# A change to a kernel

A Trainium2 kernel in raw Bass. Each change is traced through the code before it is run; then its result is given, and at the end why.

## The inputs

From the reference program:

~~~python
D_MODEL = 1024
BATCH = 1
SEQ = 512
DEPTH = 1
N_MIXERS = 3
HEAD_DIM = 64
N_HEADS = D_MODEL // HEAD_DIM
Q_DIM = N_HEADS * HEAD_DIM
Q_BLOCK = 128
ALIBI_MAX = 8.0
NORM_EPS = 1e-6
NEG_BIG = -1e30
FORCE_SCORE = 1e4
NSA_KV_HEADS = 4
NSA_GROUP = N_HEADS // NSA_KV_HEADS
NSA_KV_DIM = NSA_KV_HEADS * HEAD_DIM
CMP_BLOCK = 32
CMP_STRIDE = 16
CMP_HIDDEN = 256
SEL_BLOCK = 64
N_SELECT = 16
NSA_WINDOW = 512
NSA_IN = Q_DIM + 6 * NSA_KV_DIM + 3 * N_HEADS
SWA_KV_HEADS = 2
SWA_GROUP = N_HEADS // SWA_KV_HEADS
SWA_KV_DIM = SWA_KV_HEADS * HEAD_DIM
SWA_WINDOW = 128
SWA_IN = Q_DIM + 2 * SWA_KV_DIM
FOX_HEADS = N_HEADS
FOX_IN = 3 * Q_DIM + FOX_HEADS
D_FF = 2816
CONV_WIDTH = 3
N_NSA_LAYERS = (DEPTH - 0 + N_MIXERS - 1) // N_MIXERS
N_SWA_LAYERS = (DEPTH - 1 + N_MIXERS - 1) // N_MIXERS
N_FOX_LAYERS = (DEPTH - 2 + N_MIXERS - 1) // N_MIXERS
kernel_name = 'hybrid_nsa_swa_fox_convglu'
_drawn_inputs = setup_inputs
def setup_inputs(seed: int = 0) -> dict:
    key = jax.random.key(seed)
    k = jax.random.split(key, 20)
    def dense(kk, shape, fan_in):
        return jax.random.normal(kk, shape, jnp.float32) * fan_in ** -0.5
    def gain(kk, shape):
        return 1.0 + 0.05 * jax.random.normal(kk, shape, jnp.float32)
    return {
        'x': jax.random.normal(k[0], (BATCH, SEQ, D_MODEL), jnp.float32),
        'attn_norm': gain(k[1], (DEPTH, D_MODEL)),
        'mlp_norm': gain(k[2], (DEPTH, D_MODEL)),
        'final_norm': gain(k[3], (D_MODEL,)),
        'nsa_w_in': dense(k[4], (N_NSA_LAYERS, D_MODEL, NSA_IN), D_MODEL),
        'nsa_cmp_pos': 0.1 * jax.random.normal(k[5], (N_NSA_LAYERS, 2, CMP_BLOCK, HEAD_DIM), jnp.float32),
        'nsa_cmp_w1': dense(k[6], (N_NSA_LAYERS, 2, CMP_BLOCK * HEAD_DIM, CMP_HIDDEN), CMP_BLOCK * HEAD_DIM),
        'nsa_cmp_w2': dense(k[7], (N_NSA_LAYERS, 2, CMP_HIDDEN, HEAD_DIM), CMP_HIDDEN),
        'nsa_w_out': dense(k[8], (N_NSA_LAYERS, Q_DIM, D_MODEL), Q_DIM),
        'swa_w_in': dense(k[9], (N_SWA_LAYERS, D_MODEL, SWA_IN), D_MODEL),
        'swa_sinks': 0.5 * jax.random.normal(k[10], (N_SWA_LAYERS, N_HEADS), jnp.float32),
        'swa_w_out': dense(k[11], (N_SWA_LAYERS, Q_DIM, D_MODEL), Q_DIM),
        'fox_w_in': dense(k[12], (N_FOX_LAYERS, D_MODEL, FOX_IN), D_MODEL),
        'fox_f_bias': jax.random.uniform(k[13], (N_FOX_LAYERS, FOX_HEADS), jnp.float32, minval=2.0, maxval=5.0),
        'fox_w_out': dense(k[14], (N_FOX_LAYERS, Q_DIM, D_MODEL), Q_DIM),
        'mlp_w_up': dense(k[15], (DEPTH, D_MODEL, 2 * D_FF), D_MODEL),
        'mlp_conv_w': dense(k[16], (DEPTH, CONV_WIDTH, 2 * D_FF), CONV_WIDTH),
        'mlp_conv_b': 0.02 * jax.random.normal(k[17], (DEPTH, 2 * D_FF), jnp.float32),
        'mlp_w_down': dense(k[18], (DEPTH, D_FF, D_MODEL), D_FF),
    }
def setup_inputs(seed=0):
    import zlib
    import numpy as np
    out = dict(_drawn_inputs(seed))
    spreads = {}
    factors = {'mlp_conv_b': 4.121}
    for name, (base, spread) in spreads.items():
        noise = np.random.default_rng([zlib.crc32(name.encode()), seed]).standard_normal(out[name].shape)
        drawn = base * np.exp(spread * noise) if base else spread * noise
        out[name] = __import__('jax').numpy.asarray(drawn.astype(out[name].dtype))
    for name, factor in factors.items():
        out[name] = (out[name] * factor).astype(out[name].dtype)
    return out
~~~

## The kernel

This version passes the check below. Parts that the changes do not touch are left out, as marked.

~~~python
from contextlib import ExitStack
import concourse.bass as bass
from concourse import mybir
F32 = mybir.dt.float32
F32R = mybir.dt.float32r
ALU = mybir.AluOpType
ACT = mybir.ActivationFunctionType
AX = mybir.AxisListType.X
P = 128
T = 512
D = 1024
TB = T // P
KT = D // P
HD = 64
HEADS = D // HD
GROUPS = 4
R = HEADS // GROUPS
KV = GROUPS * HD
COL_KC, COL_VC, COL_KS, COL_VS, COL_KW, COL_VW, COL_GATE = (D + n * KV for n in range(7))
W_IN = COL_GATE + 3 * HEADS
COL_GATE_TILE = W_IN - P
GATE_ROW = P - 3 * HEADS
CMP, STRIDE = 32, 16
NC = T // STRIDE
TP = T + CMP // 2
CJ = CMP * HD // P
HID = 256
FF = 2816
FT = FF // P
EPS = 1e-6
SCALE = HD ** -0.5
MASKED = 1e32
GELU_C = 0.7978845608028654
SLOPE_STEP = 2.0 ** (-8.0 * R / HEADS)
RING = 4
N_GATE = 0
N_CMP = 1
N_FIRST = [N_CMP + GROUPS]
# ... lines 39 to 42 left out
N_GRP = N_CMP + GROUPS + 2 * CJ // RING
N_OUT = N_GRP + 4 * GROUPS
N_UP = N_OUT + KT
N_DOWN = N_UP + 2 * FT
N_END = N_DOWN + FT
UNITS = 2 * TB + 1
SCORE_UNITS = [[(0, 1)], [(0, 2)], [(0, 3)], [(0, 0), (1, 0)], [(1, 1)], [(1, 2)], [(1, 3)], 'compressed', None]
SCORED = len(SCORE_UNITS) - 1
U_WIN, U_CMP = 3, 7
STEPS = R * UNITS
AHEAD = 14
BEHIND = 3
W_HID = {-14: (0, 6), -13: (6, 9), -12: (9, 11), -11: (11, 13), -10: (13, 16)}
W_Q = {-9: (0, 2), -8: (2, 4), -7: (4, 6), -6: (6, 8)}
W_V = {-5: (0, 3), -4: (3, 6), -3: (6, 8)}
W_KC, W_GELU, W_GT = -13, -9, -5
TURN = BEHIND + 1
SC_RING, TR_RING, PT_RING = 2, 3, 4
PROJECT = [(4, 6), (12, 6), (22, 6), (30, 6)]
V_POS, V_CB = 0, 2 * CJ
V_A = V_CB + 2 * FT
V_CW = V_A
N_CONST = 11
def slot(n):
    return (n + 3) % RING
def slopes():
    return [2.0 ** (-8.0 * (r + 1) / HEADS) for r in range(R)]
def group_tile(G, i):
    return N_FIRST[i] if first_group(G) else N_GRP + i + RING * G
def first_group(G):
    return isinstance(G, int) and G == 0
def poff(i):
    return P * i * (i + 1) // 2
# ... lines 76 to 80 left out
def build(nc, x, attn_norm, mlp_norm, final_norm, nsa_w_in, cmp_pos, cmp_w1, cmp_w2, nsa_w_out, mlp_w_up, conv_w, conv_b, mlp_w_down, out):
    ctx = ExitStack()
    w_in, w_out, w_up, w_down = (w[0] for w in (nsa_w_in, nsa_w_out, mlp_w_up, mlp_w_down))
    with ctx:
# ... lines 85 to 96 left out
        def sem(name):
            return ctx.enter_context(nc.semaphore(name))
# ... lines 99 to 118 left out
        def region(specs, at=base):
            made = []
            for name, shape, dt in specs:
                t, at = sb(name, shape, dt, at=at)
                made.append(t)
            return made
# ... lines 125 to 129 left out
            ("gel", [P, 2, HID], F32), ("gel2", [P, 2, HID], F32),
            ("gTr", [P, GROUPS, 2, TB, NC], F32), ("w2d", [P, 2, 2, HD], F32), ("w2v", [P, 2, HD], F32),
            ("blk", [P, 2, CJ, GROUPS, NC], F32)], at=base + 3 * P * 4 + TB * D * 4)
        (qq, kk_h, kk_l, vv, vvc, prob, pt_h, pt_l, otmp, osum, oT_h, oT_l, sc_c, pbd, vT, mn, mn_c, sums, rs) = region([
            ("qq", [P, R, T], F32R), ("kk_h", [P, 2, T], F32R), ("kk_l", [P, 2, T], F32R),
            ("vv", [P, 2, TB, 2, HD], F32R), ("vvc", [P, 2, HD], F32R), ("prob", [P, 2, 2, poff(TB)], F32),
            ("pt_h", [P, PT_RING, T], F32R), ("pt_l", [P, PT_RING, T], F32R), ("otmp", [P, T], F32), ("osum", [P, 2, T], F32),
            ("oT_h", [P, KT, T], F32R), ("oT_l", [P, KT, T], F32R),
            ("sc_c", [P, 2, TB, NC], F32), ("pbd", [P, 2, TB, TB, NC], F32), ("vT", [P, T], F32),
            ("mn", [P, 2, 2 * TB], F32), ("mn_c", [P, 2, TB], F32), ("sums", [P, 2, 3, TB], F32), ("rs", [P, 2, 3, TB], F32)])
        aT_h, aT_l, conv, th, act, fgain, mgain = region([
            ("aT_h", [P, FT, T], F32R), ("aT_l", [P, FT, T], F32R),
            ("conv", [P, RING, T], F32), ("th", [P, 2, T], F32), ("act", [P, 2, T], F32), ("fgain", [P, D], F32), ("mgain", [P, D], F32)],
# ... lines 143 to 145 left out
        bank = [ctx.enter_context(nc.psum_tensor(f"bank{n}", [P, 512], F32)) for n in range(8)]
        pj = bank[0:2]
# ... lines 148 to 150 left out
        def kv_bank(G):
            return pj[1] if first_group(G) else pj[0]
# ... lines 153 to 157 left out
        again_in, mgain_in, fgain_in = sem("again_in"), sem("mgain_in"), sem("fgain_in")
# ... lines 159 to 161 left out
        wh_done, wl_done, tile_done = sem("wh_done"), sem("wl_done"), sem("tile_done")
        sq_done, mean_done, rstd_done, xn_done = sem("sq_done"), sem("mean_done"), sem("rstd_done"), sem("xn_done")
        vecT_ready, vec_done = sem("vecT_ready"), sem("vec_done")
        xT_ready, hT_h_done, hT_done = sem("xT_ready"), sem("hT_h_done"), sem("hT_done")
        pj_evac = sem("pj_evac")
        glT_done, gateT_ready, gate_tanh, gates_done = sem("glT_done"), sem("gateT_ready"), sem("gate_tanh"), sem("gates_done")
        c_copied = sem("c_copied")
        blks_done, blkh_done, blk_done = sem("blks_done"), sem("blkh_done"), sem("blk_done")
        gel_step, gel_tanh, gelT_ready, gT_done = sem("gel_step"), sem("gel_tanh"), sem("gelT_ready"), sem("gT_done")
        cmp_ready, kkch_done, cmp_done = sem("cmp_ready"), sem("kkch_done"), sem("cmp_done")
        bias_done, pbd_clear = sem("bias_done"), sem("pbd_clear")
        kvh_done, vT_done, gel_mid = sem("kvh_done"), sem("vT_done"), sem("gel_mid")
        vvc_done = sem("vvc_done")
        qh_done = sem("qh_done")
        scores_ready, masked, exp_done = sem("scores_ready"), sem("masked"), sem("exp_done")
        c_min, c_shifted, c_exp, c_sum = sem("c_min"), sem("c_shifted"), sem("c_exp"), sem("c_sum")
        recip_done, rs_done, p_scaled, diag_done = sem("recip_done"), sem("rs_done"), sem("p_scaled"), sem("diag_done")
# ... lines 179 to 186 left out
        C_MASKED = SC_RING
        C_TR = 2 * UNITS
        C_PT = TR_RING
        C_AV = PT_RING
        C_O = 2
        C_CONV = RING
        C_AH = 2
# ... lines 194 to 257 left out
        def _(pool):
# ... lines 259 to 289 left out
            def low(n, more=None):
                s = slot(n)
                pool.wait_ge(wh_done, n + 1 if more is None else n + 1 + RING * more)
                g.tensor_tensor(wl[:, s, :], raw[:, s, :], wh[:, s, :].bitcast(F32), ALU.subtract).then_inc(wl_done, 1)
            def scale(X, par, b):
                pool.wait_ge(rs_done, 3 * X + 1 + b)
                pool.sem_inc(scale_begun, 1)
                for i in range(TB):
                    p = prob[:, par, b, poff(i):poff(i) + (i + 1) * P]
                    g.tensor_scalar(p, p, rs[:, par, 1 + b, i:i + 1], 1.0, ALU.mult, ALU.mult).then_inc(p_scaled, 1)
            def scale_head(X, par):
                scale(X, par, 0)
                scale(X, par, 1)
            for t in range(TB):
                rms(0, t)
            low(N_GATE)
            for n in range(N_CMP, N_GRP + 2 * RING - 1):
                low(n)
            scale_head(0, 0)
            low(N_GRP + 2 * RING - 1)
            with pool.Fori(0, GROUPS - 1) as i:
                for r in range(R):
                    scale_head(R * i + r + 1, (r + 1) % 2)
                    low(N_GRP + 2 * RING + r, i)
            for r in range(R - 1):
                scale_head(R * (GROUPS - 1) + r + 1, (r + 1) % 2)
            for n in range(N_OUT + RING, N_UP):
                low(n)
            for t in range(TB):
                if t == TB - 1:
# ... lines 320 to 331 left out
        def _(act_):
            a = nc.scalar
            def high(n, more=None):
                s = slot(n)
                stream_wait(act_, n, more)
                if n >= RING:
                    act_.wait_ge(tile_done, n - RING + 1 if more is None else n - RING + 1 + RING * more)
                a.activation(wh[:, s, :], raw[:, s, :], ACT.Copy).then_inc(wh_done, 1)
# ... lines 340 to 348 left out
            for e in range(2):
                a.dma_start(w2d[:, :, e, :], cmp_w2[0, 0].rearrange("(h p) d -> p h d", p=P)).then_inc(w2_in, 16)
            a.dma_start(w2v[:, :, :], cmp_w2[0, 1].rearrange("(h p) d -> p h d", p=P)).then_inc(w2_in, 16)
            a.dma_start(mgain[:, :], mlp_norm.broadcast_to([P, D])).then_inc(mgain_in, 16)
            a.dma_start(fgain[:, :], final_norm.rearrange("(a d) -> a d", a=1).broadcast_to([P, D])).then_inc(fgain_in, 16)
            def square(which, t, junk):
                a.activation(junk, xs[:, t, :], ACT.Square, accum_out=sumsq[:, which, t:t + 1]).then_inc(sq_done, 1)
            def hT_high(which, t):
                for h in range(2):
                    act_.wait_ge(xT_ready, 2 * TB * which + 2 * t + h + 1)
                    a.activation(hT_h[:, 4 * h:4 * h + 4, t * P:(t + 1) * P], bank[2 * t + h][:, :].rearrange("p (k c) -> p k c", c=P), ACT.Copy)\
                        .then_inc(hT_h_done, 1)
# ... lines 361 to 391 left out
            def gelu_tanh(c):
                act_.wait_ge(gel_step, 4 * c + 3)
                a.activation(gel2[:, c, :], gel2[:, c, :], ACT.Tanh, scale=GELU_C).then_inc(gel_tanh, 1)
# ... lines 395 to 408 left out
            def pt_high(G, w):
                n = unit_cols(w)
                act_.wait_ge(tr_ready, STEPS * G + w + 1 + C_TR)
                act_.wait_ge(av_done, STEPS * G + w + 1)
                a.activation(pt_h[:, w % PT_RING, 0:n], tr[w % TR_RING][:, 0:n], ACT.Copy).then_inc(pth_done, 1)
            def o_copy(G, r):
                half = (r % 2) * HD
                act_.wait_ge(av_done, STEPS * G + UNITS * (r + 1) + C_AV)
                a.activation(otmp[half:half + HD, :], ob[r % 2][HD:P, :], ACT.Copy).then_inc(o_copied, 1)
            def o_high(G, r):
                half = (r % 2) * HD
                act_.wait_ge(o_summed, R * G + r + 1 + C_O)
                a.activation(oT_h[half:half + HD, bass.ds(2 * G + r // 2, 1), :], osum[half:half + HD, r % 2:r % 2 + 1, :], ACT.Copy)\
                    .then_inc(oh_done, 1)
            def q_high(G, q):
                act_.wait_ge(tile_done, group_tile(G, 2 * q) + 1)
                for e in range(2):
                    rows_ = slice(HD * e, HD * e + HD)
                    a.activation(qq[rows_, 2 * q + e, :], pj[0][rows_, :], ACT.Copy, scale=-SCALE).then_inc(qh_done, 1)
            def k_high(G, b):
                act_.wait_ge(tile_done, group_tile(G, 1) + 1)
                for half in (b, 1 - b):
                    a.activation(kk_h[HD * half:HD * half + HD, b, :], kv_bank(G)[HD * b:HD * b + HD, :], ACT.Copy).then_inc(kvh_done, 1)
            def v_copy(G):
                act_.wait_ge(tile_done, group_tile(G, 3) + 1)
                a.activation(vT[:, :], kv_bank(G)[:, :], ACT.Copy).then_inc(vT_done, 1)
            def v_high(G, b):
                act_.wait_ge(gateT_ready, G + 2)
                if b == 1:
                    act_.wait_ge(pj_evac, 6 * G + 5 + GROUPS)
                a.activation(vv[:, b, :, 0, :], kv_bank(G)[:, :].rearrange("p (t b d) -> p b t d", t=TB, b=2)[:, b, :, :], ACT.Copy).then_inc(kvh_done, 1)
            def steps(G, first, last, project_next):
                for w in range(first, last):
                    r, u = divmod(w, UNITS)
                    if w > BEHIND and u == BEHIND:
                        o_copy(G, r - 1)
                    if 0 <= w and (project_next or w < STEPS):
                        pt_high(G, w)
                    if 0 <= w + AHEAD - 1 and (project_next or w + AHEAD - 1 < STEPS):
                        exp_unit(G, w + AHEAD - 1)
                    if w > BEHIND and u == BEHIND:
                        o_high(G, r - 1)
                    for q in range(CJ // RING):
                        if w - 1 in W_HID and W_HID[w - 1][0] < RING * (q + 1) <= W_HID[w - 1][1]:
                            high(N_W1[1] + q + RING)
                    if w == W_KC + 1:
                        act_.wait_ge(cmp_ready, 1)
                        a.activation(kkc_h[:, :, :].rearrange("p g n -> p (g n)"), bank[6][:, 0:GROUPS * NC], ACT.Copy).then_inc(kkch_done, 1)
                    if w == W_GELU:
                        gelu_tanh(1)
                    if w == -5:
                        high(N_FIRST[2] + RING)
                        q_high(0, 1)
                    if w == -2:
                        v_copy(0)
                        high(N_FIRST[3] + RING)
                    if w in (-1, 0):
                        v_high(0, w + 1)
                    if not project_next:
                        continue
                    if w == 10:
                        act_.wait_ge(scores_ready, SCORED * (R * G + 2))
                        q_high(G + 1, 0)
                        high(N_GRP + 2 * RING, G)
                    if w == 18:
                        act_.wait_ge(scores_ready, SCORED * (R * G + 3) + U_WIN + 1)
                        k_high(G + 1, 0)
                        high(N_GRP + 2 * RING + 1, G)
                    if w == 20:
                        act_.wait_ge(scores_ready, SCORED * (R * G + 3) + U_CMP)
                        k_high(G + 1, 1)
                    if w == 28:
                        act_.wait_ge(scores_ready, SCORED * (R * G + 4))
                        q_high(G + 1, 1)
                        high(N_GRP + 2 * RING + 2, G)
                    if w == 36:
                        v_copy(G + 1)
                        high(N_GRP + 2 * RING + 3, G)
                    if w == 37:
                        act_.wait_ge(av_done, STEPS * G + STEPS - UNITS + TB + C_AV)
                        v_high(G + 1, 0)
                    if w == 38:
                        act_.wait_ge(av_done, STEPS * G + STEPS - 1 + C_AV)
                        v_high(G + 1, 1)
            high(N_FIRST[0] + RING)
            q_high(0, 0)
            for n in range(N_W1[0] + RING, N_W1[0] + RING + CJ // RING):
                high(n)
            gelu_tanh(0)
            high(N_FIRST[1] + RING)
            k_high(0, 0)
            k_high(0, 1)
            steps(0, -AHEAD, TURN, True)
            with act_.Fori(0, GROUPS - 1) as G:
                steps(G, TURN, STEPS + TURN, True)
            steps(GROUPS - 1, TURN, STEPS + TURN, False)
            for n in range(N_OUT + RING, N_UP):
                high(n)
            for t in range(TB):
                if t == TB - 1:
# ... lines 509 to 544 left out
        def _(dve):
# ... lines 546 to 608 left out
            def gelu(c):
                x_, y_ = gel[:, c, :], gel2[:, c, :]
                dve.wait_ge(tile_done, N_W1[c] + CJ // RING)
                v_.tensor_copy(x_, hid[c][:, 0:HID]).then_inc(gel_step, 1)
                dve.wait_ge(gel_step, 4 * c + 1)
                v_.tensor_tensor(y_, x_, x_, ALU.mult).then_inc(gel_step, 1)
                dve.wait_ge(gel_step, 4 * c + 2)
                v_.tensor_scalar(y_, y_, 0.044715, 1.0, ALU.mult, ALU.add).then_inc(gel_mid, 1)
                dve.wait_ge(gel_mid, 2 * c + 1)
                v_.tensor_tensor(y_, y_, x_, ALU.mult).then_inc(gel_step, 1)
            def gelu_end(c):
                x_, y_ = gel[:, c, :], gel2[:, c, :]
                dve.wait_ge(gel_tanh, c + 1)
                v_.tensor_scalar(y_, y_, 0.5, 0.5, ALU.mult, ALU.add).then_inc(gel_mid, 1)
                dve.wait_ge(gel_mid, 2 * c + 2)
                v_.tensor_tensor(x_, y_, x_, ALU.mult).then_inc(gel_step, 1)
# ... lines 625 to 662 left out
            def diagonal(G, r):
                par = r % 2
                X = R * G + r
# ... lines 666 to 669 left out
            def pt_low(G, w):
                n = unit_cols(w)
                dve.wait_ge(pth_done, STEPS * G + w + 1)
                s = w % PT_RING
                v_.tensor_tensor(pt_l[:, s, 0:n], tr[w % TR_RING][:, 0:n], pt_h[:, s, 0:n].bitcast(F32), ALU.subtract).then_inc(pt_done, 1)
            def o_sum(G, r):
                half = (r % 2) * HD
                dve.wait_ge(o_copied, R * G + r + 1)
                v_.tensor_tensor(osum[half:half + HD, r % 2, :], ob[r % 2][0:HD, :], otmp[half:half + HD, :], ALU.add).then_inc(o_summed, 1)
            def o_low(G, r):
                half = (r % 2) * HD
                dve.wait_ge(oh_done, R * G + r + 1)
                dst = (slice(half, half + HD), bass.ds(2 * G + r // 2, 1), slice(None))
                v_.tensor_tensor(oT_l[dst], osum[half:half + HD, r % 2:r % 2 + 1, :], oT_h[dst].bitcast(F32), ALU.subtract).then_inc(oT_done, 1)
            def q_low(G, q):
                for e in range(2):
                    rows_, other = slice(HD * e, HD * e + HD), slice(HD - HD * e, P - HD * e)
                    dve.wait_ge(qh_done, 4 * G + 2 * q + e + 1)
                    m = v_.scalar_tensor_tensor(qq[other, 2 * q + e, :], pj[0][rows_, :], -SCALE, qq[rows_, 2 * q + e, :].bitcast(F32),
                                                ALU.mult, ALU.subtract)
                m.then_inc(pj_evac, 1)
            def k_low(G, b):
                same, other = slice(HD * b, HD * b + HD), slice(HD - HD * b, P - HD * b)
                dve.wait_ge(kvh_done, 6 * G + 2 * b + 2)
                for dst in (same, other):
                    m = v_.tensor_tensor(kk_l[dst, b, :], kv_bank(G)[same, :], kk_h[same, b, :].bitcast(F32), ALU.subtract)
                m.then_inc(pj_evac, 1)
            def v_low(G, b):
                dve.wait_ge(kvh_done, 6 * G + 5 + b)
                v_.tensor_tensor(vv[:, b, :, 1, :], kv_bank(G)[:, :].rearrange("p (t b d) -> p b t d", t=TB, b=2)[:, b, :, :],
                                 vv[:, b, :, 0, :].bitcast(F32), ALU.subtract).then_inc(pj_evac, 1)
            def vc_split(G):
                v_.tensor_copy(vvc[:, 0:1, :], vvc_all[:, bass.ds(G, 1), :]).then_inc(vvc_done, 1)
                dve.wait_ge(vvc_done, 2 * G + 1)
                v_.tensor_tensor(vvc[:, 1:2, :], vvc_all[:, bass.ds(G, 1), :], vvc[:, 0:1, :].bitcast(F32), ALU.subtract).then_inc(vvc_done, 1)
            def steps(G, first, last, project_next):
                for w in range(first, last):
                    r, u = divmod(w, UNITS)
                    if w > BEHIND and u == BEHIND:
                        o_sum(G, r - 1)
                    if project_next or w + AHEAD < STEPS:
                        mask_unit(G, w + AHEAD)
                    if 0 <= w and (project_next or w < STEPS):
                        pt_low(G, w)
                    if w > BEHIND and u == BEHIND:
                        o_low(G, r - 1)
                    for before, what in ((8, 1), (4, 2), (3, 0), (2, None)):
                        X, rest = divmod(w + before, UNITS)
                        if rest == 0 and X >= 0 and (project_next or X < R):
                            row_scales(G, X, what) if what is not None else diagonal(G, X)
                    if w == W_KC + 1:
                        dve.wait_ge(kkch_done, 1)
                        v_.tensor_tensor(kkc_l[:, :, :].rearrange("p g n -> p (g n)"), bank[6][:, 0:nb],
                                         kkc_h[:, :, :].rearrange("p g n -> p (g n)").bitcast(F32), ALU.subtract).then_inc(cmp_done, 1)
                    if w == W_GELU:
                        gelu(1)
                    if w == W_GELU + 2:
                        gelu_end(1)
                    if w == W_GT + 1:
                        dve.wait_ge(gelT_ready, 2)
                        for rep in range(TB):
                            v_.tensor_copy(gTr[:, :, :, rep, :], bank[5][:, 0:2 * nb].rearrange("p (a g n) -> p g a n", a=2, g=GROUPS))\
                                .then_inc(gT_done, 1)
                    if w == -5:
                        q_low(0, 1)
                    if w in (-1, 0):
                        v_low(0, w + 1)
                    if w == 1:
                        dve.wait_ge(cmp_ready, 2)
                        v_.tensor_copy(vvc_all[:, :, :], bank[7][:, 0:GROUPS * HD].rearrange("p (g d) -> p g d", g=GROUPS)).then_inc(cmp_done, 1)
                        dve.wait_ge(cmp_done, 2)
                        vc_split(0)
                    if not project_next:
                        continue
                    if w == 10:
                        q_low(G + 1, 0)
                    if w == 18:
                        k_low(G + 1, 0)
                    if w == 20:
                        k_low(G + 1, 1)
                    if w == 28:
                        q_low(G + 1, 1)
                    if w in (37, 38):
                        v_low(G + 1, w - 37)
                    if w == STEPS + BEHIND:
                        dve.wait_ge(av_done, STEPS * G + STEPS + C_AV)
                        vc_split(G + 1)
            q_low(0, 0)
            gelu(0)
            gelu_end(0)
            v_.memset(pbd[:, :, :, :, :].rearrange("p a b c n -> p (a b c n)"), 0.0).then_inc(pbd_clear, 1)
            k_low(0, 0)
            k_low(0, 1)
# ... lines 763 to 815 left out
        def _(pe):
# ... lines 817 to 827 left out
            def project(n, dst, more=None, k0=0, k1=KT):
                if k0 == 0:
                    tile_ready(n, more)
                s = slot(n)
                for k in range(k0, k1):
                    c = slice(k * P, (k + 1) * P)
                    t_.matmul(dst[:, :], wh[:, s, c], hT_h[:, k, :], start=(k == 0), stop=False)
                    t_.matmul(dst[:, :], wh[:, s, c], hT_l[:, k, :], start=False, stop=False)
                    m = t_.matmul(dst[:, :], wl[:, s, c], hT_h[:, k, :], start=False, stop=(k == KT - 1))
                if k1 == KT:
                    m.then_inc(tile_done, 1)
# ... lines 839 to 872 left out
            def gelu_T(c):
                pe.wait_ge(gel_step, 4 * c + 4)
                for h in range(2):
                    m = t_.transpose(bank[4 + c][:, h * nb:h * nb + nb], gel[:, c, h * P:(h + 1) * P], ident[:, :])
                m.then_inc(gelT_ready, 1)
            def second(c):
                pe.wait_ge(gT_done, TB * c + 1)
                pe.wait_ge(w2_in, 48)
                if c == 0:
                    for h in range(2):
                        m = t_.matmul(bank[6][:, 0:nb], w2d[:, h, :, :].rearrange("p e d -> p (e d)"), gT[:, h, :], start=(h == 0), stop=(h == 1))
                else:
                    for g in range(GROUPS):
                        for h in range(2):
                            m = t_.matmul(bank[7][:, g * HD:(g + 1) * HD], gTr[:, g, h, :, :].rearrange("p r n -> p (r n)"), w2v[:, h, :],
                                          start=(h == 0), stop=(h == 1))
                m.then_inc(cmp_ready, 1)
# ... lines 890 to 926 left out
            def value_unit(G, w):
# ... lines 928 to 930 left out
                if u == 0:
                    pe.wait_ge(o_summed, R * G + r + 1)
                pe.wait_ge(pt_done, STEPS * G + w + 1 + C_PT)
                w_ = (vvc[:, :, :] if u == UNITS - 1 else vv[:, b, j, :, :]).rearrange("p a d -> p (a d)")
                dst = ob[r % 2][:, T - n:T]
                t_.matmul(dst, w_, pt_h[:, s, 0:n], start=(u == 0), stop=False)
                t_.matmul(dst, w_, pt_l[:, s, 0:n], start=False, stop=(u == UNITS - 1)).then_inc(av_done, 1)
            def evacuated_by(G, n):
                return 6 * G + n + GROUPS
            def evacuated(G, n):
                pe.wait_ge(pj_evac, evacuated_by(G, n))
            def v_transpose(G):
                pe.wait_ge(vT_done, G + 1)
                for t in range(TB):
                    m = t_.transpose(kv_bank(G)[:, t * P:(t + 1) * P], vT[:, t * P:(t + 1) * P], ident[:, :])
                m.then_inc(gateT_ready, 1)
            def steps(G, first, last, project_next):
                for w in range(first, last):
                    if w in W_HID:
                        hidden(1, *W_HID[w])
                    if w == W_KC:
                        second(0)
                    if w in W_Q:
                        project(N_FIRST[2], pj[0], None, *W_Q[w])
                    if w == W_GT:
                        gelu_T(1)
                    if w in W_V:
                        project(N_FIRST[3], pj[1], None, *W_V[w])
                    if w == -1:
                        v_transpose(0)
                    if w == 0:
                        second(1)
                    if project_next or w + AHEAD < STEPS:
                        for at, n in ((0, 2), (U_WIN, 3), (2 * UNITS, 4)):
                            if w + AHEAD == STEPS + at and at < 2 * UNITS:
                                evacuated(G + 1, n)
                            if w + AHEAD == at == 2 * UNITS:
                                evacuated(G, n)
                        if w + AHEAD == 0:
                            evacuated(0, 3)
                        if w < 0 and w + AHEAD == U_CMP:
                            pe.wait_ge(cmp_done, 1)
                        score_unit(G, w + AHEAD)
                    if w < 0:
                        continue
                    if w == 0:
                        pe.wait_ge(gT_done, 1 + TB)
                    if project_next or w < STEPS:
                        transpose_unit(G, w)
                    if project_next and w >= TURN:
                        for tile, out_ in enumerate((evacuated_by(G, 6), evacuated_by(G + 1, 1), evacuated_by(G + 1, 3), evacuated_by(G + 1, 4))):
                            at, over = PROJECT[tile]
                            k0, k1 = (min(KT, max(0, (w + d - at) * KT // over)) for d in (0, 1))
                            if k1 > k0:
                                if k0 == 0:
                                    pe.wait_ge(pj_evac, out_)
                                project(N_GRP + RING + tile, pj[0], G, k0, k1)
                        if w == 37:
                            v_transpose(G + 1)
                    if w == BEHIND:
                        evacuated(G, 5)
                        pe.wait_ge(cmp_done, 2)
                    if project_next and w == STEPS + BEHIND:
                        evacuated(G + 1, 5)
                    if w == TB + BEHIND:
                        evacuated(G, 6)
                        pe.wait_ge(vvc_done, 2 * G + 2)
                    if w >= BEHIND and w - BEHIND < (STEPS if not project_next else STEPS + 1):
                        value_unit(G, w - BEHIND)
            pe.wait_ge(pj_evac, GROUPS - 1)
            pe.wait_ge(c_copied, 2 * (GROUPS - 1))
            project(N_FIRST[0], pj[0])
            hidden(0)
            pe.wait_ge(pj_evac, GROUPS)
            pe.wait_ge(c_copied, 2 * GROUPS)
            project(N_FIRST[1], pj[1])
# ... lines 1007 to 1075 left out
_INS = ['x', 'attn_norm', 'mlp_norm', 'final_norm', 'nsa_w_in', 'nsa_cmp_pos', 'nsa_cmp_w1', 'nsa_cmp_w2', 'nsa_w_out',
        'mlp_w_up', 'mlp_conv_w', 'mlp_conv_b', 'mlp_w_down']
def kernel(**inputs):
# ... lines 1079 to 1084 left out
    for name in _INS:
        a = _np.ascontiguousarray(inputs[name])
        arrays[f"in_{name}"] = a
        args.append(nc.dram_tensor(f"in_{name}", a.shape, _mybir.dt.from_np(a.dtype), kind="ExternalInput").ap())
    args.append(nc.dram_tensor("out_x", (1, T, D), F32, kind="ExternalOutput").ap())
# ... lines 1090 to 1093 left out
~~~

## The check

Each version is built for the chip and then run in the instruction-level simulator with its race detector on. The run must end, and the outputs must be finite and agree with the reference within bounds. A version can fail by a data race, a semaphore race, a deadlock, NaN or inf, wrong values, a read of memory that it has not written, or a refusal by the build. The simulator fills memory that was never written with NaN and refuses most reads of bytes that still belong to an earlier tile. The race detector takes semaphore waits and drains, with what follows from them, as order. Queue order serves between TensorE's matmuls and transposes, except in the row-tile case below; on another engine it does not order a compute instruction's write after an earlier compute instruction's read, whatever the distance. It also counts as data races, when nothing orders them, two engines on one PSUM bank and 32-partition quadrant, reads included; two matmuls from different row tiles of one tiling mode into one bank and quadrant; and two Pool instructions in which different Q7 cores both read or both write the same 16 partitions, the cores being counted from each operand's start partition. A wait on an engine's compute instruction covers its earlier compute instructions. Most reads of SBUF or PSUM bytes last written under another tensor's name are refused, padding included.

## Change 1, to the kernel above

~~~diff
--- before.py
+++ after.py
@@ -56,9 +56,9 @@
 W_Q = {-9: (0, 2), -8: (2, 4), -7: (4, 6), -6: (6, 8)}
 W_V = {-5: (0, 3), -4: (3, 6), -3: (6, 8)}
 W_KC, W_GELU, W_GT = -13, -9, -5
-TURN = BEHIND + 1
+TURN = BEHIND + 3
 SC_RING, TR_RING, PT_RING = 2, 3, 4
-PROJECT = [(4, 6), (12, 6), (22, 6), (30, 6)]
+PROJECT = [(6, 4), (12, 4), (19, 5), (26, 5)]
 V_POS, V_CB = 0, 2 * CJ
 V_A = V_CB + 2 * FT
 V_CW = V_A
@@ -130,13 +130,15 @@
             ("gel", [P, 2, HID], F32), ("gel2", [P, 2, HID], F32),
             ("gTr", [P, GROUPS, 2, TB, NC], F32), ("w2d", [P, 2, 2, HD], F32), ("w2v", [P, 2, HD], F32),
             ("blk", [P, 2, CJ, GROUPS, NC], F32)], at=base + 3 * P * 4 + TB * D * 4)
-        (qq, kk_h, kk_l, vv, vvc, prob, pt_h, pt_l, otmp, osum, oT_h, oT_l, sc_c, pbd, vT, mn, mn_c, sums, rs) = region([
+        (qq, kk_h, kk_l, vv, vvc, prob, pt_h, pt_l, otmp, osum, oT_h, oT_l, sc_c, pbd, vT, mn, mn_c, sums, rs,
+         q_stage, k_stage, v_stage) = region([
             ("qq", [P, R, T], F32R), ("kk_h", [P, 2, T], F32R), ("kk_l", [P, 2, T], F32R),
             ("vv", [P, 2, TB, 2, HD], F32R), ("vvc", [P, 2, HD], F32R), ("prob", [P, 2, 2, poff(TB)], F32),
             ("pt_h", [P, PT_RING, T], F32R), ("pt_l", [P, PT_RING, T], F32R), ("otmp", [P, T], F32), ("osum", [P, 2, T], F32),
             ("oT_h", [P, KT, T], F32R), ("oT_l", [P, KT, T], F32R),
             ("sc_c", [P, 2, TB, NC], F32), ("pbd", [P, 2, TB, TB, NC], F32), ("vT", [P, T], F32),
-            ("mn", [P, 2, 2 * TB], F32), ("mn_c", [P, 2, TB], F32), ("sums", [P, 2, 3, TB], F32), ("rs", [P, 2, 3, TB], F32)])
+            ("mn", [P, 2, 2 * TB], F32), ("mn_c", [P, 2, TB], F32), ("sums", [P, 2, 3, TB], F32), ("rs", [P, 2, 3, TB], F32),
+            ("q_stage", [P, T], F32), ("k_stage", [P, T], F32), ("v_stage", [P, TB, 2, HD], F32)])
         aT_h, aT_l, conv, th, act, fgain, mgain = region([
             ("aT_h", [P, FT, T], F32R), ("aT_l", [P, FT, T], F32R),
             ("conv", [P, RING, T], F32), ("th", [P, 2, T], F32), ("act", [P, 2, T], F32), ("fgain", [P, D], F32), ("mgain", [P, D], F32)],
@@ -164,13 +166,14 @@
         vecT_ready, vec_done = sem("vecT_ready"), sem("vec_done")
         xT_ready, hT_h_done, hT_done = sem("xT_ready"), sem("hT_h_done"), sem("hT_done")
         pj_evac = sem("pj_evac")
+        staged, q_done, k_done, v_done = sem("staged"), sem("q_done"), sem("k_done"), sem("v_done")
         glT_done, gateT_ready, gate_tanh, gates_done = sem("glT_done"), sem("gateT_ready"), sem("gate_tanh"), sem("gates_done")
         c_copied = sem("c_copied")
         blks_done, blkh_done, blk_done = sem("blks_done"), sem("blkh_done"), sem("blk_done")
         gel_step, gel_tanh, gelT_ready, gT_done = sem("gel_step"), sem("gel_tanh"), sem("gelT_ready"), sem("gT_done")
         cmp_ready, kkch_done, cmp_done = sem("cmp_ready"), sem("kkch_done"), sem("cmp_done")
         bias_done, pbd_clear = sem("bias_done"), sem("pbd_clear")
-        kvh_done, vT_done, gel_mid = sem("kvh_done"), sem("vT_done"), sem("gel_mid")
+        kvh_done, gel_mid = sem("kvh_done"), sem("gel_mid")
         vvc_done = sem("vvc_done")
         qh_done = sem("qh_done")
         scores_ready, masked, exp_done = sem("scores_ready"), sem("masked"), sem("exp_done")
@@ -297,6 +300,13 @@
                 for i in range(TB):
                     p = prob[:, par, b, poff(i):poff(i) + (i + 1) * P]
                     g.tensor_scalar(p, p, rs[:, par, 1 + b, i:i + 1], 1.0, ALU.mult, ALU.mult).then_inc(p_scaled, 1)
+            def q_low(G, q):
+                for e in range(2):
+                    rows_, other = slice(HD * e, HD * e + HD), slice(HD - HD * e, P - HD * e)
+                    pool.wait_ge(qh_done, 4 * G + 2 * q + e + 1)
+                    g.tensor_tensor(qq[other, 2 * q + e, :], q_stage[rows_, :], qq[rows_, 2 * q + e, :].bitcast(F32), ALU.subtract)\
+                        .then_inc(q_done, 1)
+                    pool.wait_ge(q_done, 4 * G + 2 * q + e + 1)
             def scale_head(X, par):
                 scale(X, par, 0)
                 scale(X, par, 1)
@@ -305,14 +315,22 @@
             low(N_GATE)
             for n in range(N_CMP, N_GRP + 2 * RING - 1):
                 low(n)
+                for q in range(2):
+                    if n == N_FIRST[2 * q] + RING:
+                        pool.wait_ge(wl_done, n + 1)
+                        q_low(0, q)
             scale_head(0, 0)
-            low(N_GRP + 2 * RING - 1)
             with pool.Fori(0, GROUPS - 1) as i:
                 for r in range(R):
                     scale_head(R * i + r + 1, (r + 1) % 2)
-                    low(N_GRP + 2 * RING + r, i)
+                    if r % 2:
+                        pool.wait_ge(p_scaled, 2 * TB * (R * i + r + 2))
+                        q_low(i + 1, r // 2)
+                    low(N_GRP + 2 * RING - 1 + r, i)
             for r in range(R - 1):
                 scale_head(R * (GROUPS - 1) + r + 1, (r + 1) % 2)
+                if r == 0:
+                    low(N_OUT + RING - 1)
             for n in range(N_OUT + RING, N_UP):
                 low(n)
             for t in range(TB):
@@ -349,8 +367,6 @@
             for e in range(2):
                 a.dma_start(w2d[:, :, e, :], cmp_w2[0, 0].rearrange("(h p) d -> p h d", p=P)).then_inc(w2_in, 16)
             a.dma_start(w2v[:, :, :], cmp_w2[0, 1].rearrange("(h p) d -> p h d", p=P)).then_inc(w2_in, 16)
-            a.dma_start(mgain[:, :], mlp_norm.broadcast_to([P, D])).then_inc(mgain_in, 16)
-            a.dma_start(fgain[:, :], final_norm.rearrange("(a d) -> a d", a=1).broadcast_to([P, D])).then_inc(fgain_in, 16)
             def square(which, t, junk):
                 a.activation(junk, xs[:, t, :], ACT.Square, accum_out=sumsq[:, which, t:t + 1]).then_inc(sq_done, 1)
             def hT_high(which, t):
@@ -420,23 +436,36 @@
                 act_.wait_ge(o_summed, R * G + r + 1 + C_O)
                 a.activation(oT_h[half:half + HD, bass.ds(2 * G + r // 2, 1), :], osum[half:half + HD, r % 2:r % 2 + 1, :], ACT.Copy)\
                     .then_inc(oh_done, 1)
+            def q_copy(G, q):
+                act_.wait_ge(tile_done, group_tile(G, 2 * q) + 1)
+                if q or not first_group(G):
+                    act_.wait_ge(q_done, 4 * G + 2 * q)
+                a.activation(q_stage[:, :], pj[0][:, :], ACT.Copy, scale=-SCALE).then_inc(staged, 1)
             def q_high(G, q):
-                act_.wait_ge(tile_done, group_tile(G, 2 * q) + 1)
+                act_.wait_ge(staged, 5 * G + 1 + 2 * q)
                 for e in range(2):
                     rows_ = slice(HD * e, HD * e + HD)
-                    a.activation(qq[rows_, 2 * q + e, :], pj[0][rows_, :], ACT.Copy, scale=-SCALE).then_inc(qh_done, 1)
+                    a.activation(qq[rows_, 2 * q + e, :], q_stage[rows_, :], ACT.Copy).then_inc(qh_done, 1)
+            def k_copy(G):
+                act_.wait_ge(tile_done, group_tile(G, 1) + 1)
+                if not first_group(G):
+                    act_.wait_ge(k_done, 2 * G)
+                a.activation(k_stage[:, :], kv_bank(G)[:, :], ACT.Copy).then_inc(staged, 1)
             def k_high(G, b):
-                act_.wait_ge(tile_done, group_tile(G, 1) + 1)
+                act_.wait_ge(staged, 5 * G + 2)
                 for half in (b, 1 - b):
-                    a.activation(kk_h[HD * half:HD * half + HD, b, :], kv_bank(G)[HD * b:HD * b + HD, :], ACT.Copy).then_inc(kvh_done, 1)
+                    a.activation(kk_h[HD * half:HD * half + HD, b, :], k_stage[HD * b:HD * b + HD, :], ACT.Copy).then_inc(kvh_done, 1)
+            def vT_copy(G):
+                act_.wait_ge(tile_done, group_tile(G, 3) + 1)
+                a.activation(vT[:, :], kv_bank(G)[:, :], ACT.Copy).then_inc(staged, 1)
             def v_copy(G):
-                act_.wait_ge(tile_done, group_tile(G, 3) + 1)
-                a.activation(vT[:, :], kv_bank(G)[:, :], ACT.Copy).then_inc(vT_done, 1)
+                act_.wait_ge(gateT_ready, G + 2)
+                if not first_group(G):
+                    act_.wait_ge(v_done, 2 * G)
+                a.activation(v_stage[:, :, :, :], kv_bank(G)[:, :].rearrange("p (t b d) -> p t b d", t=TB, b=2), ACT.Copy).then_inc(staged, 1)
             def v_high(G, b):
-                act_.wait_ge(gateT_ready, G + 2)
-                if b == 1:
-                    act_.wait_ge(pj_evac, 6 * G + 5 + GROUPS)
-                a.activation(vv[:, b, :, 0, :], kv_bank(G)[:, :].rearrange("p (t b d) -> p b t d", t=TB, b=2)[:, b, :, :], ACT.Copy).then_inc(kvh_done, 1)
+                act_.wait_ge(staged, 5 * G + 5)
+                a.activation(vv[:, b, :, 0, :], v_stage[:, :, b, :], ACT.Copy).then_inc(kvh_done, 1)
             def steps(G, first, last, project_next):
                 for w in range(first, last):
                     r, u = divmod(w, UNITS)
@@ -446,7 +475,7 @@
                         pt_high(G, w)
                     if 0 <= w + AHEAD - 1 and (project_next or w + AHEAD - 1 < STEPS):
                         exp_unit(G, w + AHEAD - 1)
-                    if w > BEHIND and u == BEHIND:
+                    if w > BEHIND and u == BEHIND + 1 and r > 0:
                         o_high(G, r - 1)
                     for q in range(CJ // RING):
                         if w - 1 in W_HID and W_HID[w - 1][0] < RING * (q + 1) <= W_HID[w - 1][1]:
@@ -457,44 +486,57 @@
                     if w == W_GELU:
                         gelu_tanh(1)
                     if w == -5:
+                        q_copy(0, 1)
                         high(N_FIRST[2] + RING)
                         q_high(0, 1)
                     if w == -2:
+                        vT_copy(0)
+                        high(N_FIRST[3] + RING)
+                    if w == -1:
                         v_copy(0)
-                        high(N_FIRST[3] + RING)
-                    if w in (-1, 0):
-                        v_high(0, w + 1)
+                        v_high(0, 0)
+                    if w == 0:
+                        v_high(0, 1)
                     if not project_next:
                         continue
                     if w == 10:
+                        q_copy(G + 1, 0)
+                    if w == 11:
                         act_.wait_ge(scores_ready, SCORED * (R * G + 2))
                         q_high(G + 1, 0)
-                        high(N_GRP + 2 * RING, G)
-                    if w == 18:
+                    if w == 16:
+                        k_copy(G + 1)
+                    if w == 17:
                         act_.wait_ge(scores_ready, SCORED * (R * G + 3) + U_WIN + 1)
                         k_high(G + 1, 0)
-                        high(N_GRP + 2 * RING + 1, G)
                     if w == 20:
                         act_.wait_ge(scores_ready, SCORED * (R * G + 3) + U_CMP)
                         k_high(G + 1, 1)
-                    if w == 28:
+                    if w == 24:
+                        q_copy(G + 1, 1)
+                    if w == 25:
                         act_.wait_ge(scores_ready, SCORED * (R * G + 4))
                         q_high(G + 1, 1)
-                        high(N_GRP + 2 * RING + 2, G)
-                    if w == 36:
+                    if w == 31:
+                        vT_copy(G + 1)
+                    if w == 34:
                         v_copy(G + 1)
-                        high(N_GRP + 2 * RING + 3, G)
-                    if w == 37:
+                    if w == 35:
                         act_.wait_ge(av_done, STEPS * G + STEPS - UNITS + TB + C_AV)
                         v_high(G + 1, 0)
                     if w == 38:
                         act_.wait_ge(av_done, STEPS * G + STEPS - 1 + C_AV)
                         v_high(G + 1, 1)
+                    for i, at in enumerate((14, 23, 32, 41)):
+                        if w == at:
+                            high(N_GRP + 2 * RING + i, G)
+            q_copy(0, 0)
             high(N_FIRST[0] + RING)
             q_high(0, 0)
             for n in range(N_W1[0] + RING, N_W1[0] + RING + CJ // RING):
                 high(n)
             gelu_tanh(0)
+            k_copy(0)
             high(N_FIRST[1] + RING)
             k_high(0, 0)
             k_high(0, 1)
@@ -502,6 +544,9 @@
             with act_.Fori(0, GROUPS - 1) as G:
                 steps(G, TURN, STEPS + TURN, True)
             steps(GROUPS - 1, TURN, STEPS + TURN, False)
+            act_.wait_ge(v_done, 2 * GROUPS)
+            a.dma_start(mgain[:, :], mlp_norm.broadcast_to([P, D])).then_inc(mgain_in, 16)
+            a.dma_start(fgain[:, :], final_norm.rearrange("(a d) -> a d", a=1).broadcast_to([P, D])).then_inc(fgain_in, 16)
             for n in range(N_OUT + RING, N_UP):
                 high(n)
             for t in range(TB):
@@ -681,23 +726,15 @@
                 dve.wait_ge(oh_done, R * G + r + 1)
                 dst = (slice(half, half + HD), bass.ds(2 * G + r // 2, 1), slice(None))
                 v_.tensor_tensor(oT_l[dst], osum[half:half + HD, r % 2:r % 2 + 1, :], oT_h[dst].bitcast(F32), ALU.subtract).then_inc(oT_done, 1)
-            def q_low(G, q):
-                for e in range(2):
-                    rows_, other = slice(HD * e, HD * e + HD), slice(HD - HD * e, P - HD * e)
-                    dve.wait_ge(qh_done, 4 * G + 2 * q + e + 1)
-                    m = v_.scalar_tensor_tensor(qq[other, 2 * q + e, :], pj[0][rows_, :], -SCALE, qq[rows_, 2 * q + e, :].bitcast(F32),
-                                                ALU.mult, ALU.subtract)
-                m.then_inc(pj_evac, 1)
             def k_low(G, b):
                 same, other = slice(HD * b, HD * b + HD), slice(HD - HD * b, P - HD * b)
-                dve.wait_ge(kvh_done, 6 * G + 2 * b + 2)
+                dve.wait_ge(kvh_done, 6 * G + 2 * b + 1)
                 for dst in (same, other):
-                    m = v_.tensor_tensor(kk_l[dst, b, :], kv_bank(G)[same, :], kk_h[same, b, :].bitcast(F32), ALU.subtract)
-                m.then_inc(pj_evac, 1)
+                    m = v_.tensor_tensor(kk_l[dst, b, :], k_stage[same, :], kk_h[same, b, :].bitcast(F32), ALU.subtract)
+                m.then_inc(k_done, 1)
             def v_low(G, b):
                 dve.wait_ge(kvh_done, 6 * G + 5 + b)
-                v_.tensor_tensor(vv[:, b, :, 1, :], kv_bank(G)[:, :].rearrange("p (t b d) -> p b t d", t=TB, b=2)[:, b, :, :],
-                                 vv[:, b, :, 0, :].bitcast(F32), ALU.subtract).then_inc(pj_evac, 1)
+                v_.tensor_tensor(vv[:, b, :, 1, :], v_stage[:, :, b, :], vv[:, b, :, 0, :].bitcast(F32), ALU.subtract).then_inc(v_done, 1)
             def vc_split(G):
                 v_.tensor_copy(vvc[:, 0:1, :], vvc_all[:, bass.ds(G, 1), :]).then_inc(vvc_done, 1)
                 dve.wait_ge(vvc_done, 2 * G + 1)
@@ -705,13 +742,13 @@
             def steps(G, first, last, project_next):
                 for w in range(first, last):
                     r, u = divmod(w, UNITS)
-                    if w > BEHIND and u == BEHIND:
+                    if u == BEHIND + 1 and r > 0:
                         o_sum(G, r - 1)
                     if project_next or w + AHEAD < STEPS:
                         mask_unit(G, w + AHEAD)
                     if 0 <= w and (project_next or w < STEPS):
                         pt_low(G, w)
-                    if w > BEHIND and u == BEHIND:
+                    if u == BEHIND + 2 and r > 0:
                         o_low(G, r - 1)
                     for before, what in ((8, 1), (4, 2), (3, 0), (2, None)):
                         X, rest = divmod(w + before, UNITS)
@@ -730,8 +767,6 @@
                         for rep in range(TB):
                             v_.tensor_copy(gTr[:, :, :, rep, :], bank[5][:, 0:2 * nb].rearrange("p (a g n) -> p g a n", a=2, g=GROUPS))\
                                 .then_inc(gT_done, 1)
-                    if w == -5:
-                        q_low(0, 1)
                     if w in (-1, 0):
                         v_low(0, w + 1)
                     if w == 1:
@@ -741,20 +776,17 @@
                         vc_split(0)
                     if not project_next:
                         continue
-                    if w == 10:
-                        q_low(G + 1, 0)
                     if w == 18:
                         k_low(G + 1, 0)
-                    if w == 20:
+                    if w == 21:
                         k_low(G + 1, 1)
-                    if w == 28:
-                        q_low(G + 1, 1)
-                    if w in (37, 38):
-                        v_low(G + 1, w - 37)
+                    if w == 36:
+                        v_low(G + 1, 0)
+                    if w == 39:
+                        v_low(G + 1, 1)
                     if w == STEPS + BEHIND:
                         dve.wait_ge(av_done, STEPS * G + STEPS + C_AV)
                         vc_split(G + 1)
-            q_low(0, 0)
             gelu(0)
             gelu_end(0)
             v_.memset(pbd[:, :, :, :, :].rearrange("p a b c n -> p (a b c n)"), 0.0).then_inc(pbd_clear, 1)
@@ -935,12 +967,11 @@
                 dst = ob[r % 2][:, T - n:T]
                 t_.matmul(dst, w_, pt_h[:, s, 0:n], start=(u == 0), stop=False)
                 t_.matmul(dst, w_, pt_l[:, s, 0:n], start=False, stop=(u == UNITS - 1)).then_inc(av_done, 1)
-            def evacuated_by(G, n):
-                return 6 * G + n + GROUPS
-            def evacuated(G, n):
-                pe.wait_ge(pj_evac, evacuated_by(G, n))
+            def split(G, queries, keys):
+                pe.wait_ge(q_done, 4 * G + 2 * queries)
+                pe.wait_ge(k_done, 2 * G + keys)
             def v_transpose(G):
-                pe.wait_ge(vT_done, G + 1)
+                pe.wait_ge(staged, 5 * G + 4)
                 for t in range(TB):
                     m = t_.transpose(kv_bank(G)[:, t * P:(t + 1) * P], vT[:, t * P:(t + 1) * P], ident[:, :])
                 m.then_inc(gateT_ready, 1)
@@ -951,6 +982,8 @@
                     if w == W_KC:
                         second(0)
                     if w in W_Q:
+                        if w - 1 not in W_Q:
+                            pe.wait_ge(staged, 2)
                         project(N_FIRST[2], pj[0], None, *W_Q[w])
                     if w == W_GT:
                         gelu_T(1)
@@ -961,13 +994,11 @@
                     if w == 0:
                         second(1)
                     if project_next or w + AHEAD < STEPS:
-                        for at, n in ((0, 2), (U_WIN, 3), (2 * UNITS, 4)):
-                            if w + AHEAD == STEPS + at and at < 2 * UNITS:
-                                evacuated(G + 1, n)
-                            if w + AHEAD == at == 2 * UNITS:
-                                evacuated(G, n)
-                        if w + AHEAD == 0:
-                            evacuated(0, 3)
+                        for at, queries, keys in ((0, 1, 1), (U_WIN, 1, 2), (2 * UNITS, 2, 2)):
+                            if w + AHEAD == STEPS + at:
+                                split(G + 1, queries, keys)
+                            if w + AHEAD == at < TURN + AHEAD:
+                                split(G, queries, keys)
                         if w < 0 and w + AHEAD == U_CMP:
                             pe.wait_ge(cmp_done, 1)
                         score_unit(G, w + AHEAD)
@@ -978,24 +1009,24 @@
                     if project_next or w < STEPS:
                         transpose_unit(G, w)
                     if project_next and w >= TURN:
-                        for tile, out_ in enumerate((evacuated_by(G, 6), evacuated_by(G + 1, 1), evacuated_by(G + 1, 3), evacuated_by(G + 1, 4))):
+                        for tile in range(4):
                             at, over = PROJECT[tile]
                             k0, k1 = (min(KT, max(0, (w + d - at) * KT // over)) for d in (0, 1))
                             if k1 > k0:
                                 if k0 == 0:
-                                    pe.wait_ge(pj_evac, out_)
+                                    pe.wait_ge(staged, 5 * (G + 1) + tile)
                                 project(N_GRP + RING + tile, pj[0], G, k0, k1)
-                        if w == 37:
+                        if w == 33:
                             v_transpose(G + 1)
                     if w == BEHIND:
-                        evacuated(G, 5)
+                        pe.wait_ge(v_done, 2 * G + 1)
                         pe.wait_ge(cmp_done, 2)
                     if project_next and w == STEPS + BEHIND:
-                        evacuated(G + 1, 5)
+                        pe.wait_ge(v_done, 2 * (G + 1) + 1)
                     if w == TB + BEHIND:
-                        evacuated(G, 6)
+                        pe.wait_ge(v_done, 2 * G + 2)
                         pe.wait_ge(vvc_done, 2 * G + 2)
-                    if w >= BEHIND and w - BEHIND < (STEPS if not project_next else STEPS + 1):
+                    if w >= BEHIND and w - BEHIND < (STEPS + TURN - BEHIND if project_next else STEPS):
                         value_unit(G, w - BEHIND)
             pe.wait_ge(pj_evac, GROUPS - 1)
             pe.wait_ge(c_copied, 2 * (GROUPS - 1))
~~~

### Trace

1. The diff, in order.
- `TURN` goes from 4 to 6 and `PROJECT` is re-timed.
- `q_stage`, `k_stage`, `v_stage` (2 KiB each) join the region.
- Semaphores `staged`, `q_done`, `k_done`, `v_done` are added; `vT_done` goes.
- Pool gains `q_low`, and its `low` calls move by one head.
- ACT: the `mgain`/`fgain` DMAs move after the steps; copies out of `pj` into stages are added; `high` moves to w = 14, 23, 32, 41; `o_high` is one step later.
- DVE: `q_low` goes; `k_low` and `v_low` read stages; `k_low` now waits for `6 * G + 2 * b + 1`; `o_sum` and `o_low` are later.
- PE: `pj_evac` waits become `split`, `staged` and `v_done` waits.

2. Space. The listed tensors end at 104224 bytes past the region's start, and with the stages at 110368. The aT region is 2·45056 + 8192 + 4·4096 = 114688 bytes, but its start is left out. If the starts agree, `fgain` (106496 to 110592) lies over `k_stage` and `v_stage`. That fits the moved DMA behind `act_.wait_ge(v_done, 2 * GROUPS)`: `v_done` 8 is the last DVE stage read, and its wait `kvh_done` 24 covers ACT's reads. The prologue region is partly left out, so its end cannot be compared.

3. `staged` count. ACT issues q_copy(0,0)=1, k_copy=2, q_copy(0,1)=3, vT_copy=4, v_copy=5. PE waits for 2 before N_FIRST[2] at w=-9, which frees both pj banks, the later N_FIRST[3] tile included. In the loop with G=0 the tiles wait for 5, 6, 7, 8, and `v_transpose(1)` for 9: v_copy(0), q_copy(1,0), k_copy(1), q_copy(1,1), vT_copy(1). With G=2: 15 to 18, then 19. Each bank is read before it is overwritten.

4. Loop split. STEPS is 36. The prologue runs w=-14..5, the body 6..41, the last pass 6..41. `split` fires at w=-14, -11 and 4 in the prologue, since 18 < 20, and at w=22, 25 and 40 in the body. Value units reach STEPS + 2 at w=41, and the next pass starts at unit 3. Nothing is dropped. `high` at w=41 with G=2 is tile 13+8+3+8=32=N_OUT+3, and the Pool's extra `low(N_OUT + RING - 1)` is the same tile.

5. Can Pool `q_low` conflict between Q7 cores? Its e=0 writes partitions 64..127 from cores 0..3, where a full-width instruction uses cores 4..7. Before it stands `wl_done` n+1, or `p_scaled` 2*TB*(4i+r+2). For i=0, r=1 that is 24: heads 0, 1, 2 at eight each. For r=3 it is 40, five heads. Each e ends in a wait on `q_done`. The Trainium skill's GPSIMD page asks for such a wait where a Pool instruction reads partitions that a different core wrote in the preceding Pool instruction. Both inputs are in SBUF, so the engine may read them.

6. Deadlock through the Pool? `q_low(i+1,0)` follows the scales of head 2, whose row scales come on DVE at w=10 and 14; PE needs it at w=22. `q_low(i+1,1)` follows head 4, at w=28 and 32, and PE needs it at w=40. Head 4's scores need only the first query pair. q_copy(1,1) at w=24 waits for `q_done` 6, which the first of these gives. No cycle appears.

7. Stage reuse on ACT. q_copy(G,1) waits for `q_done` 4G+2, which implies `qh_done` 4G+2, so both ACT reads are over. v_copy waits for `v_done` 2G, which implies `kvh_done` through the previous group's last `v_high`. k_copy(1) waits for `k_done` 2, implying only `kvh_done` 3, although ACT's fourth read of `k_stage` is number 4. Is that covered? PE waits for `v_done` 1 at w=3, which implies `kvh_done` 5, and projects the k tile at w=12..15; `tile_done` brings that to ACT. Covered.

8. Now the keys. `k_high(G, b)` runs `for half in (b, 1 - b)` and writes `kk_h[HD * half:HD * half + HD, b, :]`, one `kvh_done` each. For G=0, b=0: increment 1 is partitions 0..63, increment 2 is partitions 64..127; b=1 gives 3 (64..127) and 4 (0..63). `k_low` formerly waited for 2 and 4; it now waits for 1 and 3. Its own read, `kk_h[same, b, :]`, is the first written half, so that read is right. But `k_done` then says nothing of the second half.

9. Who reads the second half? `qq` holds a head's high part in one 64-partition half and its low part in the other, and the key is copied to both halves to be contracted with both. The score matmuls therefore need both halves of `kk_h[:, b]`. PE's new gate is `split(0, 1, 1)` at w=-14: `q_done` ≥ 2 and `k_done` ≥ 1. `q_done` 2 comes from `q_high(0, 0)`, issued on ACT before either `k_high`. `k_done` 1 reaches ACT only through `kvh_done` 1. Neither orders activation number 2 before score unit 0.

10. Could another wait cover it? In the body, yes: `k_high(G+1,0)` is at ACT w=17, and PE at w=21 waits for `pt_done` of unit 18, which comes through `pth_done` from ACT at w=18. For b=1, ACT w=20 is covered by value unit 21 at PE w=24, ahead of unit 39 at w=25. In the prologue no value unit or transpose has run. `hidden(1, 0, 6)` takes chunks from tiles 11 and 12, whose `high` calls precede `k_high(0, 0)`; tile 14, the last `high` before the steps, precedes it too. `masked` is DVE's and cannot bring ACT's second copy for unit 0. `score_unit` is left out, so a private wait there cannot be excluded, but no printed line suggests one.

11. At w=-11, `split(0, 1, 2)` asks for `k_done` 2, implying `kvh_done` 3, while partitions 0..63 of `kk_h[:, 1]` arrive with 4. The same gap stands unless an exp result is awaited in between. In time, ACT's second copy runs while DVE's two subtractions run, so values may well come out right; the order is still missing.

12. Weighing. Counts, tile numbers, Pool core ordering and bank reuse close on paper. The remaining fault is the prologue's read of the second half of `kk_h` by PE against ACT's write, with no wait chain between them. The forecast is a data race in SBUF at the first score units. Doubt rests on the left-out `score_unit`.

Verdict before the run: it fails with a data race (chance of passing: 20 in 100).

### Result

The version failed with a data race.

~~~text
RaceCondition: Single-core race (core 0)
READ(kk_h_84) without proper synchronization with prior op WRITE(kk_h_84) which is Activation instruction #59, but this READ is only synchronized with Activation instructions through #58.
Prior Instruction I-935 : ACT Activation out=[dt.float32r@kk_h_84_set+65536:[[1024, 64], [1, 512]]] in=[dt.float32@k_stage_103_set:[[512, 64], [1, 512]], 0, 1, 0] func=ActivationFunctionType.Copy  update:S[kvh_done]++1
Current Instruction I-3585 :  PE Matmult wait:S[masked]>=1 out=[dt.float32@bank2_set:[[512, 128], [1, 256]]] in=[dt.float32r@kk_h_84_set:[[1024, 128], [1, 256]], dt.float32r@qq_83_set+128:[[2048, 128], [1, 128]]] start_tensor_calc=True stop_tensor_calc=False tile_size=(128, 128) tile_position=(0, 0) 
~~~

## Trying a fix

Steps 8 and 9 found this. I-935, ACT #59, is `k_high(0, 0)`'s second copy, into `kk_h` from partition 64; I-3585 reads all 128 partitions, ordered only through #58. `k_done` must again imply both copies, so `k_low`'s changed wait is the line; it also mends step 11's `b=1` gap.

~~~diff
--- before.py
+++ after.py
@@ -729,5 +729,5 @@
             def k_low(G, b):
                 same, other = slice(HD * b, HD * b + HD), slice(HD - HD * b, P - HD * b)
-                dve.wait_ge(kvh_done, 6 * G + 2 * b + 1)
+                dve.wait_ge(kvh_done, 6 * G + 2 * b + 2)
                 for dst in (same, other):
                     m = v_.tensor_tensor(kk_l[dst, b, :], k_stage[same, :], kk_h[same, b, :].bitcast(F32), ALU.subtract)
~~~

With waits for 2 and 4 in group 0, and six more per group, each `k_done` follows both key copies, so PE's `split` orders both halves. ACT issues both copies at w=17 or w=20, before DVE needs them at w=18 or w=21, so no cycle appears. It also covers all four reads of `k_stage`. The risk is a second fault behind this early one, in the stage overlay or left-out lines. Chance of passing: 77 in 100.

The patched version passed the check.

The run confirms that waiting for both increments of each `k_high` removes the race for b = 0 and shows no second fault; the patched version was not run on a chip. Step 11's gap for b = 1 was never reported, and no run tested it alone. The patch cures the fault by restoring the wait from before the change. It gives up one overlap: both subtractions of a `k_low` read only the half that the first copy wrote, yet now wait for the second copy too.

## Why change 1 failed

The rule comes from the Trainium skill's overview page: engines run in parallel and synchronize only through semaphores, so a read on one engine needs a chain that covers every write it reads on another. Before the change, `evacuated(0, 3)` held PE until `k_low` had run for both b, each after both copies.

A chip would be exposed too: the same page calls unsynced concurrent access to the same memory a real hazard, and PE could multiply stale key rows. Whether timing would show it there is not run.

The trace in hindsight. The forecast was right. Steps 8 and 9 decided it, and they hold. The result settles step 10's doubt about a private wait in `score_unit`: no such wait covered the second copy. Step 10's tile numbers for `hidden` rested on left-out lines, and so did step 9's account of how the score matmuls use `qq`. Step 11's second gap, for b = 1, was not reached by the failing run; the patched version closes it through the wait for 4.

To carry over. When a consumer's wait is lowered to the one producer increment that it reads, and its own semaphore also releases another engine, check that every write this other engine reads is still covered, the prologue included, where the waits that cover it in the body may not have been reached.
